# A change to a kernel

A Trainium2 kernel in raw Bass for eight cores. Each change is traced through the code before it is run; then its result is given, and at the end why.

## The inputs

From the reference program:

~~~python
D_MODEL = 1024
BATCH = 8
SEQ = 2048
DEPTH = 1
HEAD_DIM = 64
N_HEADS = 8
N_KV_HEADS = 2
WINDOW = 128
BLOCK = 128
NUM_BUCKETS = 32
MAX_DISTANCE = 128
CONV_CH = 512
CONV_WIDTH = 31
D_FF = int(math.ceil(8 * D_MODEL / 3 / 256) * 256)
Q_COLS = N_HEADS * HEAD_DIM
KV_COLS = N_KV_HEADS * HEAD_DIM
CONV_COLS = 2 * CONV_CH
GATE_COLS = 2 * D_MODEL
IN_COLS = Q_COLS + 2 * KV_COLS + CONV_COLS + GATE_COLS
ALPHA = (2.0 * DEPTH) ** 0.25
BETA = (8.0 * DEPTH) ** -0.25
LN_EPS = 1e-5
NEG_INF = -1e30
kernel_name = "hybrid_gated_conformer_swa_encoder"
def setup_inputs(seed: int = 0) -> dict:
    key = jax.random.key(seed)
    ks = jax.random.split(key, 24)
    f32 = jnp.float32
    nrm = lambda k, shp, s: jax.random.normal(k, shp, f32) * s
    gain = lambda k, shp: 1.0 + nrm(k, shp, 0.02)
    w_in = nrm(ks[1], (DEPTH, D_MODEL, IN_COLS), D_MODEL ** -0.5)
    v0 = Q_COLS + KV_COLS
    w_in = w_in.at[:, :, v0:v0 + KV_COLS].multiply(BETA)
    return {
        "x": jax.random.normal(ks[0], (BATCH, SEQ, D_MODEL), f32),
        "ln_in_g": gain(ks[2], (D_MODEL,)),
        "ln_in_b": nrm(ks[3], (D_MODEL,), 0.02),
        "rel_bias": nrm(ks[4], (NUM_BUCKETS, N_HEADS), 0.1),
        "w_in": w_in,
        "b_gate": nrm(ks[5], (DEPTH, GATE_COLS), 0.02),
        "conv_w": nrm(ks[6], (DEPTH, CONV_WIDTH, CONV_CH), CONV_WIDTH ** -0.5),
        "conv_b": nrm(ks[7], (DEPTH, CONV_CH), 0.02),
        "conv_ln_g": gain(ks[8], (DEPTH, CONV_CH)),
        "conv_ln_b": nrm(ks[9], (DEPTH, CONV_CH), 0.02),
        "w_conv_out": nrm(ks[10], (DEPTH, CONV_CH, D_MODEL), BETA * CONV_CH ** -0.5),
        "w_attn_out": nrm(ks[11], (DEPTH, Q_COLS, D_MODEL), BETA * Q_COLS ** -0.5),
        "sink": nrm(ks[12], (DEPTH, N_HEADS), 0.5),
        "w_out": nrm(ks[13], (DEPTH, D_MODEL, D_MODEL), BETA * D_MODEL ** -0.5),
        "ln1_g": gain(ks[14], (DEPTH, D_MODEL)),
        "ln1_b": nrm(ks[15], (DEPTH, D_MODEL), 0.02),
        "w_gate": nrm(ks[16], (DEPTH, D_MODEL, D_FF), BETA * D_MODEL ** -0.5),
        "w_up": nrm(ks[17], (DEPTH, D_MODEL, D_FF), BETA * D_MODEL ** -0.5),
        "w_down": nrm(ks[18], (DEPTH, D_FF, D_MODEL), BETA * D_FF ** -0.5),
        "ln2_g": gain(ks[19], (DEPTH, D_MODEL)),
        "ln2_b": nrm(ks[20], (DEPTH, D_MODEL), 0.02),
    }
~~~

## The kernel

This version passes the check below. Parts that the changes do not touch are left out, as marked.

~~~python
import numpy as np
import concourse.bass as bass
import concourse.mybir as mybir
from concourse.bass_utils import run_bass_kernel_spmd
F32 = mybir.dt.float32
BF16 = mybir.dt.bfloat16
AF = mybir.ActivationFunctionType
ALU = mybir.AluOpType
S = 2048
D = 1024
NT = S // 128
DFF = 2816
# ... lines 13 to 22 left out
C_SINK = 152
C_SMALL = 160
class _Op:
    __slots__ = ("eng", "fn", "dma", "deps", "sig", "token", "extra")
    def __init__(self, eng, fn, dma):
        self.eng = eng
        self.fn = fn
        self.dma = dma
# ... lines 31 to 34 left out
class Sched:
    ENGS = ("pe", "act", "dve", "pool", "sp")
# ... lines 37 to 51 left out
    def _dep(self, op, o, kind):
        if o is op:
            return
        if o.eng == op.eng and not op.dma and not o.dma:
# ... lines 56 to 60 left out
    def add(self, eng, fn, reads=(), writes=(), dma=False):
        op = _Op(eng, fn, dma)
        for r in reads:
            w = self.lastw.get(r)
            if w is not None:
                self._dep(op, w, "raw")
        for r in writes:
            w = self.lastw.get(r)
            if w is not None:
                self._dep(op, w, "waw")
            for rd in self.readers.get(r, ()):
                self._dep(op, rd, "war")
        touched = set()
        for r in list(reads) + list(writes):
            tn = r[0] if isinstance(r, tuple) else r
            if tn in self.tens:
                touched.add(tn)
        for tn in touched:
            t = self.tens[tn]
            for a in t["aliases"]:
                ta = self.tens[a]
                for o in ta["last"].values():
                    self._dep(op, o, "war")
                for o in ta["dmas"]:
                    self._dep(op, o, "war")
            if dma:
                t["dmas"].append(op)
            else:
                t["last"][eng] = op
        for r in reads:
            self.readers.setdefault(r, []).append(op)
        for r in writes:
            self.lastw[r] = op
            self.readers[r] = []
        self.ops[eng].append(op)
        self.all.append(op)
        if dma:
            self.dmas_since_fence.append(op)
        return op
    def dma(self, eng, fn, reads=(), writes=()):
        return self.add(eng, fn, reads, writes, dma=True)
    def fence(self):
        lasts = []
        for e in self.ENGS:
            for o in reversed(self.ops[e]):
                if not o.dma and o.fn is not None:
# ... lines 107 to 119 left out
    def finalize(self, nc, stack):
# ... lines 121 to 127 left out
        for q in ("sp", "pool"):
            self.slot_sems[q] = [stack.enter_context(nc.semaphore("d_%s%d" % (q, i)))
                                 for i in range(self.NSLOT)]
        for e in self.ENGS:
            cnt = 0
            nd = 0
            for op in self.ops[e]:
                if op.dma:
# ... lines 136 to 144 left out
    def run(self, ename, eng):
        seen = {}
        for op in self.ops[ename]:
# ... lines 148 to 152 left out
                    waits[key] = (sem, val)
            if op.extra is not None:
                sem, val = op.extra
                key = id(sem)
                if key not in waits or waits[key][1] < val:
                    waits[key] = (sem, val)
            for key, (sem, val) in waits.items():
                if seen.get(key, 0) < val:
                    eng.wait_ge(sem, val)
                    seen[key] = val
            if op.fn is None:
                continue
            ins = op.fn(eng)
            if op.dma:
                ins.then_inc(op.token[0], 16)
            elif op.sig:
                ins.then_inc(op.token[0], 1)
def build(debug=False):
    import contextlib
    nc = bass.Bass("TRN2", target_bir_lowering=False)
    def din(name, shape):
        return nc.dram_tensor(name, shape, F32, kind="ExternalInput").ap()
    x_d = din("x", [S, D])
    lnp_d = din("lnp", [128, 6 * D])
# ... lines 177 to 183 stand in the diff
    wco_d = din("wco", [128, 4 * 1024])
    wout_d = din("wout", [128, 8 * 1024])
    wg_d = din("wg", [NFF, 128, 1024])
    wu_d = din("wu", [NFF, 128, 1024])
    wd_d = din("wd", [128, NFF * 1024])
    out_d = nc.dram_tensor("out", [S, D], F32, kind="ExternalOutput").ap()
    dbg = {}
    if debug:
        for nm, shp in (("d_x0T", [128, 8 * S]), ("d_qT", [64, 8 * S]), ("d_kT", [64, 2 * S]),
                        ("d_v", [128, 16 * 128]), ("d_ycin", [128, 4 * S]), ("d_oT", [64, 8 * S]),
                        ("d_mT", [128, 8 * S]), ("d_hT", [128, 8 * S])):
            dbg[nm] = nc.dram_tensor(nm, shp, F32, kind="ExternalOutput").ap()
    sc = Sched()
    names = [0]
    def sb(off, shape, dt, name):
        names[0] += 1
        h = nc.alloc_sbuf_tensor_at("%s_%d" % (name, names[0]), shape, dt, offset=off)
        nbytes = int(np.prod(shape[1:])) * (4 if dt == F32 else 2)
        assert off >= SBUF_BASE and off + nbytes <= SBUF_TOP, (name, off, nbytes)
        sc.register(name, off, nbytes)
        return h, off + ((nbytes + 31) // 32) * 32
    def sbn(off, n, shape, dt, name):
        hs = []
        for i in range(n):
            h, off = sb(off, shape, dt, "%s%d" % (name, i))
            hs.append(h)
# ... lines 210 to 216 stand in the diff
    epsc, o = sb(o, [128, 8], F32, "epsc")
    NST = 8
    stt = []
    for i in range(NST):
        st, o = sb(o, [128, 12], F32, "st%d" % i)
        mv, o = sb(o, [128, 2], F32, "mv%d" % i)
        rs, o = sb(o, [128, 1], F32, "rs%d" % i)
        nm, o = sb(o, [128, 1], F32, "nm%d" % i)
        stt.append((st, mv, rs, nm))
    mvA, o = sb(o, [128, 32], F32, "mvA")
    rsA, o = sb(o, [128, 16], F32, "rsA")
    nmA, o = sb(o, [128, 16], F32, "nmA")
    mvE, o = sbn(o, 2, [128, 8], F32, "mvE")
    rsE, o = sbn(o, 2, [128, 4], F32, "rsE")
    nmE, o = sbn(o, 2, [128, 4], F32, "nmE")
    lnp, o = sb(o, [128, 6 * D], F32, "lnp")
    MT_OFF = o
    mT, o = sb(MT_OFF, [128, 8 * S], BF16, "mT")
    AD_OFF = o
    x0T, o = sb(o, [128, 8 * S], BF16, "x0T")
    ycin, o = sb(o, [128, 4 * S], BF16, "ycin")
    oT, o = sb(o, [128, 8 * S], BF16, "oT")
    wbuf, o = sbn(o, 4, [128, 1024], BF16, "wbuf")
    PH_OFF = o
    ps = nc.alloc_psum_tensor("ps", [128, 4096], F32)
    psb = ps.bitcast(BF16)
    def bank(b):
        return ps[:, b * 512:(b + 1) * 512]
    def bankbf(b):
        return psb[:, b * 1024:(b + 1) * 1024]
    lnv = lnp[:, :].rearrange("p (r d) -> p r d", r=6)
    ln_ctr = [0]
    def ln_stages(src, reg, gi, bi, dst, dst_reg, save=None):
# ... lines 250 to 264 left out
        def L1():
            sc.add("dve", lambda e: e.reciprocal(rs, rs), reads=[rk], writes=[rk])
            sc.add("dve", lambda e: e.scalar_tensor_tensor(nm, mv[:, 0:1], -1.0, rs, ALU.mult, ALU.mult),
                   reads=[mk, rk], writes=[nk])
            sc.add("act", lambda e: e.activation(src, src, AF.Identity, bias=nm, scale=rs),
                   reads=[reg, rk, nk], writes=[reg])
            sc.add("dve", lambda e: e.tensor_tensor(src, src, lnv[:, gi, :], ALU.mult),
                   reads=[reg, "lnp", "lnp2"], writes=[reg])
        def L2():
            sc.add("dve", lambda e: e.tensor_tensor(dst, src, lnv[:, bi, :], ALU.add),
                   reads=[reg, "lnp", "lnp2"], writes=[dst_reg])
        return [L0, L1, L2]
    def cast_load(dst_ap, src_ap, writes, reads=()):
        sc.dma("pool", lambda e: e.dma_start(out=dst_ap, in_=src_ap), reads=reads, writes=writes)
    def dbg_dump(name, src_handle, nparts, ncols):
        if not debug:
            return
        sc.fence()
        for c0 in range(0, ncols, 2048):
            c1 = min(ncols, c0 + 2048)
            sc.dma("pool", lambda e, c0=c0, c1=c1: e.dma_start(out=dbg[name][0:nparts, c0:c1],
                                                              in_=src_handle[0:nparts, c0:c1]))
        sc.fence()
    def load_consts():
        sc.dma("sp", lambda e: e.dma_start(out=small[:, :], in_=small_d), writes=["small"])
        sc.dma("sp", lambda e: e.dma_start(out=lnp[:, 0:2 * D], in_=lnp_d[:, 0:2 * D]), writes=["lnp"])
    def load_consts2():
# ... lines 292 to 298 stand in the diff
    glu, o = sb(o, [128, 4 * 2080], BF16, "glu")
    sig, o = sbn(o, 2, [128, 512], F32, "sig")
    PH2 = o
    NXA = 8
    NXB = 4
    xtA, _ = sbn(AD_OFF + 32768 + 16384, NXA, [128, D], F32, "xtA")
    x0b, _ = sbn(AD_OFF + 32768, NXB, [128, D], BF16, "x0b")
    cwx, _ = sbn(AD_OFF + 32768 + 8192, 4, [128, 1024], BF16, "cw")
    cwt = [(wbuf[i], "wbuf%d" % i) for i in range(4)] + [(cwx[i], "cw%d" % i) for i in range(4)]
    x0Tv = x0T[:, :].rearrange("p (k s) -> p k s", k=8)
    o = MT_OFF
    diag, o = sb(o, [128, 4 * 31 * 128], BF16, "diag")
    assert o <= AD_OFF
    gluv = glu[:, :].rearrange("p (c s) -> p c s", c=4)
    diagv = diag[:, :].rearrange("p (c j m) -> p c j m", c=4, j=31)
    ycv = ycin[:, :].rearrange("p (c s) -> p c s", c=4)
    def transpose_to(srcb, src_reg, dstv, dst_reg, t, pb):
        def f_tr(e):
            ins = None
            for kc in range(8):
                ins = e.transpose(bankbf(pb)[:, kc * 128:(kc + 1) * 128],
                                  srcb[:, kc * 128:(kc + 1) * 128], ident[:, :])
            return ins
        sc.add("pe", f_tr, reads=[src_reg, "ident"], writes=[("ps", pb)])
        sc.add("act", lambda e: e.copy(dstv[:, :, t * 128:(t + 1) * 128],
                                       bankbf(pb)[:, 0:1024].rearrange("p (k c) -> p k c", k=8)),
               reads=[("ps", pb)], writes=[dst_reg])
# ... lines 326 to 335 left out
    def proj_w(wt, wname, c0, c1, tc, pb, prows):
        def f(e):
            ins = None
            w = wt[:, :].rearrange("p (k c) -> p k c", k=8)
            for kc in range(8):
                ins = e.matmul(bank(pb)[0:prows, :], w[:, kc, c0:c1],
                               x0Tv[:, kc, tc * 512:(tc + 1) * 512],
                               start=(kc == 0), stop=(kc == 7))
            return ins
        sc.add("pe", f, reads=[wname] + x0T_regs(tc), writes=[("ps", pb)])
    def proj(slot, c0, c1, tc, pb, prows):
        proj_w(wbuf[slot], "wbuf%d" % slot, c0, c1, tc, pb, prows)
    for cc in range(4):
        sc.add("pool", lambda e, cc=cc: e.memset(gluv[:, cc, 0:15], 0.0), writes=[("glu", cc)])
        sc.add("pool", lambda e, cc=cc: e.memset(gluv[:, cc, 15 + S:30 + S], 0.0), writes=[("glu", cc)])
# ... lines 351 to 359 left out
    def glu_block(tc, ccs=(0, 1, 2, 3)):
        for cc in ccs:
# ... lines 362 to 367 left out
            sc.add("act", lambda e, sg=sg, pbk=pbk: e.activation(sg[:, :], bank(pbk), AF.Sigmoid),
                   reads=[("ps", pbk)], writes=["sig%d" % i2])
            sc.add("dve", lambda e, sg=sg, pa=pa, cc=cc, tc=tc: e.tensor_tensor(
                gluv[:, cc, 15 + tc * 512:15 + (tc + 1) * 512], bank(pa), sg[:, :], ALU.mult),
                reads=[("ps", pa), "sig%d" % i2], writes=[("glu", cc)])
# ... lines 373 to 375 left out
    def a_stage(G):
        for i in range(4):
# ... lines 378 to 385 left out
            sc.dma("sp", lambda e, t=t, xs=xs: e.dma_start(out=xs[:, :], in_=x_d[t * 128:(t + 1) * 128, :]),
# ... lines 387 to 393 left out
    def b_stage(G):
# ... lines 395 to 398 left out
        sc.add("dve", lambda e: e.reciprocal(rsA[:, 4 * G:4 * G + 4], rsA[:, 4 * G:4 * G + 4]),
               reads=[("rsA", t) for t in tl], writes=[("rsA", t) for t in tl])
        sc.add("dve", lambda e: e.scalar_tensor_tensor(
            nmAv[:, 4 * G:4 * G + 4, :], mvAv[:, 4 * G:4 * G + 4, 0:1], -1.0, rsAv[:, 4 * G:4 * G + 4, :],
            ALU.mult, ALU.mult),
            reads=[("mvA", t) for t in tl] + [("rsA", t) for t in tl], writes=[("nmA", t) for t in tl])
    def cF_stage(G, blk=None):
        for i in range(4):
# ... lines 407 to 409 left out
            sc.add("act", lambda e, xs=xs, t=t: e.activation(xs[:, :], xs[:, :], AF.Identity,
                                                             bias=nmA[:, t:t + 1], scale=rsA[:, t:t + 1]),
                   reads=[xn, ("rsA", t), ("nmA", t)], writes=[xn])
        for i in range(4):
# ... lines 414 to 418 left out
            sc.add("dve", lambda e, xs=xs: e.tensor_tensor(xs[:, :], xs[:, :], lnv[:, 0, :], ALU.mult),
# ... lines 420 to 457 left out
    dbg_dump("d_x0T", x0T, 128, 8 * S)
    o = PH2
    dwb, o = sbn(o, 2, [128, 4 * 512], F32, "dwb")
    sq, o = sb(o, [128, 4 * 512], F32, "sq")
    m2b, o = sb(o, [128, 512], F32, "m2b")
    varb, o = sb(o, [128, 512], F32, "varb")
    rstdb, o = sb(o, [128, 512], F32, "rstdb")
    tbuf, o = sbn(o, 2, [128, 512], F32, "tbuf")
    for tc in range(4):
# ... lines 467 to 470 left out
        for cc in range(4):
            pb = 4 + (cc % 2)
            def f_conv(e, cc=cc, tc=tc, pb=pb):
                ins = None
                for j in range(31):
                    ins = e.matmul(bank(pb), diagv[:, cc, j, :],
                                   gluv[:, cc, tc * 512 + j:tc * 512 + j + 512],
                                   start=(j == 0), stop=(j == 30))
                return ins
            sc.add("pe", f_conv, reads=[("glu", cc), ("diag", cc)], writes=[("ps", pb)])
            sc.add("act", lambda e, cc=cc, pb=pb, dv=dv: e.activation(
                dv[:, cc, :], bank(pb), AF.Identity, bias=small[:, C_CONVB + cc:C_CONVB + cc + 1]),
                reads=[("ps", pb), "small"], writes=[(dn, cc)])
            sc.add("act", lambda e, cc=cc, dv=dv, sqv=sqv: e.activation(sqv[:, cc, :], dv[:, cc, :], AF.Square),
                   reads=[(dn, cc)], writes=[("sq", cc)])
        def f_mean(e, dv=dv):
            ins = None
            for cc in range(4):
                ins = e.matmul(bank(6), onesm[:, :], dv[:, cc, :], start=(cc == 0), stop=(cc == 3))
            return ins
        sc.add("pe", f_mean, reads=[(dn, c) for c in range(4)] + ["onesm"], writes=[("ps", 6)])
        def f_ex2(e, sqv=sqv):
            ins = None
            for cc in range(4):
                ins = e.matmul(bank(7), onesm[:, :], sqv[:, cc, :], start=(cc == 0), stop=(cc == 3))
            return ins
        sc.add("pe", f_ex2, reads=[("sq", c) for c in range(4)] + ["onesm"], writes=[("ps", 7)])
        sc.add("act", lambda e: e.activation(m2b[:, :], bank(6), AF.Square), reads=[("ps", 6)], writes=["m2b"])
        sc.add("dve", lambda e: e.tensor_tensor(varb[:, :], bank(7), m2b[:, :], ALU.subtract),
               reads=[("ps", 7), "m2b"], writes=["varb"])
        sc.add("act", lambda e: e.activation(rstdb[:, :], varb[:, :], AF.Sqrt, bias=epsc[:, 0:1]),
               reads=["varb", "epsc"], writes=["rstdb"])
        sc.add("dve", lambda e: e.reciprocal(rstdb[:, :], rstdb[:, :]), reads=["rstdb"], writes=["rstdb"])
        for cc in range(4):
            tb = tbuf[cc % 2]
            tn = "tbuf%d" % (cc % 2)
            sc.add("dve", lambda e, cc=cc, tb=tb, dv=dv: e.tensor_tensor(tb[:, :], dv[:, cc, :], bank(6), ALU.subtract),
                   reads=[(dn, cc), ("ps", 6)], writes=[tn])
            sc.add("dve", lambda e, tb=tb: e.tensor_tensor(tb[:, :], tb[:, :], rstdb[:, :], ALU.mult),
                   reads=[tn, "rstdb"], writes=[tn])
            sc.add("act", lambda e, cc=cc, tc=tc, tb=tb: e.activation(
                ycv[:, cc, tc * 512:(tc + 1) * 512], tb[:, :], AF.Silu,
                bias=small[:, C_CONVLB + cc:C_CONVLB + cc + 1], scale=small[:, C_CONVG + cc:C_CONVG + cc + 1]),
                reads=[tn, "small"], writes=[("ycin", cc)])
    dbg_dump("d_ycin", ycin, 128, 4 * S)
    o = MT_OFF
# ... lines 517 to 560 stand in the diff
        pctr[0] += 1
        return b
    wslots = [load_w(c) for c in range(4)]
    sk_ = None
    for i in range(4):
        s_ = wslots[i]
        if i == 1:
            sk_ = load_w(4)
        if i == 2:
            sv_ = load_w(5)
        for tc in range(4):
            pb = nextbank(0, 4)
# ... lines 573 to 587 stand in the diff
            ins = None
            w = wv(sv_)
            for i in range(4):
                t = 4 * tq + i
                for kc in range(8):
                    ins = e.matmul(bank(pb)[:, i * 128:(i + 1) * 128], x0Tv[:, kc, t * 128:(t + 1) * 128],
                                   w[:, kc, :], start=(kc == 0), stop=(kc == 7))
# ... lines 595 to 601 stand in the diff
    def att_front(n, g):
        jl = [j for j in range(3) if 0 <= n + j - 1 < 16]
# ... lines 604 to 677 stand in the diff
    gab, o = sbn(o, 4, [128, 512], F32, "gab")
    t12, o = sbn(o, 4, [128, 512], F32, "t12")
    waov = wao[:, :].rearrange("p (k c) -> p k c", k=4)
    wcov = wco[:, :].rearrange("p (k c) -> p k c", k=4)
    mTv = mT[:, :].rearrange("p (k s) -> p k s", k=8)
    wout, _ = sb(SBUF_TOP - 16384, [128, 8 * 1024], BF16, "wout")
    woutv = wout[:, :].rearrange("p (k c) -> p k c", k=8)
    assert o <= SBUF_TOP - 16384
    gslots = {0: (load_w(14), load_w(22))}
    for i in range(2):
        cast_load(wao[:, i * 2048:(i + 1) * 2048], wao_d[:, i * 2048:(i + 1) * 2048], ["wao"])
    for i in range(2):
        cast_load(wco[:, i * 2048:(i + 1) * 2048], wco_d[:, i * 2048:(i + 1) * 2048], ["wco"])
    for f in range(8):
        if f + 1 < 8:
            gslots[f + 1] = (load_w(14 + f + 1), load_w(22 + f + 1))
        if 2 <= f <= 5:
            i = f - 2
            cast_load(wout[:, i * 2048:(i + 1) * 2048], wout_d[:, i * 2048:(i + 1) * 2048], ["wout"])
        sga, sgc = gslots[f]
        for tc in range(4):
            i2 = (f * 4 + tc) % 2
            b0, b1, b2, b3 = 4 * i2, 4 * i2 + 1, 4 * i2 + 2, 4 * i2 + 3
            proj(sga, 0, 128, tc, b0, 128)
            proj(sgc, 0, 128, tc, b1, 128)
            def f_ya(e, f=f, tc=tc, b2=b2):
# ... lines 704 to 712 stand in the diff
                for c in range(4):
                    ins = e.matmul(bank(b3), wcov[:, c, f * 128:(f + 1) * 128],
                                   ycv[:, c, tc * 512:(tc + 1) * 512], start=(c == 0), stop=(c == 3))
                return ins
            sc.add("pe", f_yc, reads=["wco"] + [("ycin", c) for c in range(4)], writes=[("ps", b3)])
            ga, gc = gab[2 * i2], gab[2 * i2 + 1]
            t1, t2 = t12[2 * i2], t12[2 * i2 + 1]
            gan, gcn = "gab%d" % (2 * i2), "gab%d" % (2 * i2 + 1)
            t1n, t2n = "t12%d" % (2 * i2), "t12%d" % (2 * i2 + 1)
            sc.add("act", lambda e, ga=ga, b0=b0, f=f: e.activation(
                ga[:, :], bank(b0), AF.Sigmoid, bias=small[:, C_BGATE + f:C_BGATE + f + 1]),
                reads=[("ps", b0), "small"], writes=[gan])
            sc.add("act", lambda e, gc=gc, b1=b1, f=f: e.activation(
                gc[:, :], bank(b1), AF.Sigmoid, bias=small[:, C_BGATE + 8 + f:C_BGATE + 8 + f + 1]),
                reads=[("ps", b1), "small"], writes=[gcn])
            sc.add("dve", lambda e, t1=t1, ga=ga, b2=b2: e.tensor_tensor(t1[:, :], bank(b2), ga[:, :], ALU.mult),
                   reads=[("ps", b2), gan], writes=[t1n])
            sc.add("dve", lambda e, t2=t2, gc=gc, b3=b3: e.tensor_tensor(t2[:, :], bank(b3), gc[:, :], ALU.mult),
                   reads=[("ps", b3), gcn], writes=[t2n])
            sc.add("pool", lambda e, t1=t1, t2=t2, f=f, tc=tc: e.tensor_tensor(
                mTv[:, f, tc * 512:(tc + 1) * 512], t1[:, :], t2[:, :], ALU.add),
                reads=[t1n, t2n], writes=[("mT", 4 * tc + i) for i in range(4)])
    dbg_dump("d_mT", mT, 128, 8 * S)
    o = AD_OFF
    wdn, o = sb(o, [128, NFF * 1024], BF16, "wdn")
    hid, o = sb(o, [128, NFF * 512], BF16, "hid")
    NXE = 8
    xtE, o = sbn(o, NXE, [128, D], F32, "xtE")
    hbb, o = sbn(o, 2, [128, D], BF16, "hbb")
    NZ = 3
    zb, o = sbn(o, NZ, [128, D], F32, "zb")
    sgb, o = sbn(o, 2, [128, 512], F32, "sgb")
    NWE = 6
    wE, o = sbn(o, NWE, [128, 1024], BF16, "wE")
# ... lines 747 to 764 left out
    def s5_schedule(ST):
        sched = {}
        mul_eng = "dve"
# ... lines 768 to 775 left out
        for tl in range(4):
# ... lines 777 to 787 left out
            def s0(t=t, xs=xs, xn=xn):
                sc.dma("sp", lambda e: e.dma_start(out=xs[:, :], in_=x_d[t * 128:(t + 1) * 128, :]), writes=[xn])
            def s1(t=t, xs=xs, xn=xn):
                sc.add("act", lambda e: e.activation(xs[:, :], xs[:, :], AF.Identity,
                                                     bias=nmA[:, t:t + 1], scale=rsA[:, t:t + 1]),
                       reads=[xn, ("rsA", t), ("nmA", t)], writes=[xn])
                sc.add(mul_eng, lambda e: e.tensor_tensor(xs[:, :], xs[:, :], lnv[:, 0, :], ALU.mult),
                       reads=[xn, "lnp"], writes=[xn])
                for half in range(2):
                    pb = half
                    def f_mix(e, half=half, pb=pb):
                        ins = None
                        for kc in range(8):
                            ins = e.matmul(bank(pb), mTv[:, kc, t * 128:(t + 1) * 128],
                                           woutv[:, kc, half * 512:(half + 1) * 512],
                                           start=(kc == 0), stop=(kc == 7))
                        return ins
                    sc.add("pe", f_mix, reads=[("mT", t), "wout"], writes=[("ps", pb)])
            def s2(t=t, tl=tl, xs=xs, xn=xn, st=st, sk=sk):
                sc.add("dve", lambda e: e.tensor_tensor(xs[:, :], xs[:, :], lnv[:, 1, :], ALU.add),
                       reads=[xn, "lnp"], writes=[xn])
                for half in range(2):
                    pb = half
                    sc.add("dve", lambda e, half=half, pb=pb: e.scalar_tensor_tensor(
                        xs[:, half * 512:(half + 1) * 512], xs[:, half * 512:(half + 1) * 512], ALPHA,
                        bank(pb), ALU.mult, ALU.add), reads=[xn, ("ps", pb)], writes=[xn])
# ... lines 814 to 826 left out
        def s_rn():
            sc.add("dve", lambda e: e.reciprocal(rs4[:, :], rs4[:, :]), reads=[rsn], writes=[rsn])
            sc.add("dve", lambda e: e.scalar_tensor_tensor(nm4v, mv4v[:, :, 0:1], -1.0, rs4v, ALU.mult, ALU.mult),
# ... lines 830 to 832 left out
        for tl in range(4):
# ... lines 834 to 840 left out
            def s3(tl=tl, xs=xs, xn=xn):
                sc.add("act", lambda e: e.activation(xs[:, :], xs[:, :], AF.Identity,
                                                     bias=nm4[:, tl:tl + 1], scale=rs4[:, tl:tl + 1]),
                       reads=[xn, rsn, nmn], writes=[xn])
                sc.add(mul_eng, lambda e: e.tensor_tensor(xs[:, :], xs[:, :], lnv[:, 2, :], ALU.mult),
                       reads=[xn, "lnp2"], writes=[xn])
            def s4(xs=xs, xn=xn, hb=hb, hn=hn):
                sc.add("dve", lambda e: e.tensor_tensor(xs[:, :], xs[:, :], lnv[:, 3, :], ALU.add),
                       reads=[xn, "lnp2"], writes=[xn])
                sc.add("act", lambda e: e.copy(hb[:, :], xs[:, :]), reads=[xn], writes=[hn])
# ... lines 851 to 869 left out
    for ST in range(4):
        bgs = s5_schedule(ST + 1) if ST + 1 < 4 else {}
        for ffc in range(NFF):
# ... lines 873 to 877 left out
            for (slot, pb) in ((s0, bg), (s1, bu)):
                def f_gu(e, slot=slot, pb=pb, ST=ST):
                    ins = None
                    w = wE[slot][:, :].rearrange("p (k c) -> p k c", k=8)
                    for kc in range(8):
                        ins = e.matmul(bank(pb), w[:, kc, :], mTv[:, kc, ST * 512:(ST + 1) * 512],
                                       start=(kc == 0), stop=(kc == 7))
                    return ins
                sc.add("pe", f_gu, reads=["wE%d" % slot] + [("mT", 4 * ST + i) for i in range(4)],
                       writes=[("ps", pb)])
            sg = sgb[i2]
            sc.add("act", lambda e, sg=sg, bg=bg: e.activation(sg[:, :], bank(bg), AF.Silu),
                   reads=[("ps", bg)], writes=["sgb%d" % i2])
            sc.add("dve", lambda e, sg=sg, bu=bu, ffc=ffc: e.tensor_tensor(
                hidv[:, ffc, :], bank(bu), sg[:, :], ALU.mult),
                reads=[("ps", bu), "sgb%d" % i2], writes=[("hid", ffc)])
# ... lines 894 to 900 left out
        for it in range(4 + 1):
            if it < 4:
# ... lines 903 to 910 left out
                for half in range(2):
                    pb = 2 * (tl % 2) + half
                    def f_dn(e, tl=tl, half=half, pb=pb):
                        ins = None
                        for k in range(NFF):
                            ins = e.matmul(bank(pb), hidv[:, k, tl * 128:(tl + 1) * 128],
                                           wdnv[:, k, half * 512:(half + 1) * 512],
                                           start=(k == 0), stop=(k == NFF - 1))
                        return ins
                    sc.add("pe", f_dn, reads=[("hid", k) for k in range(NFF)] + [("wdn", i) for i in range(11)],
                           writes=[("ps", pb)])
                    sc.add("dve", lambda e, z=z, hs=hs, half=half, pb=pb: e.scalar_tensor_tensor(
                        z[:, half * 512:(half + 1) * 512], hs[:, half * 512:(half + 1) * 512], ALPHA,
                        bank(pb), ALU.mult, ALU.add), reads=[hsn, ("ps", pb)], writes=[zn])
                zst[tl] = (ln_stages(z[:, :], zn, 4, 5, z[:, :], zn), z, zn, t)
                zst[tl][0][0]()
            if 0 <= it - 1 < 4:
                def fin(tup=zst[it - 1]):
# ... lines 929 to 931 left out
                    sc.dma("sp", lambda e: e.dma_start(out=out_d[t * 128:(t + 1) * 128, :], in_=z[:, :]),
                           reads=[zn])
                if it - 1 == 3 and ST < 3:
                    dn_deferred.append(fin)
                else:
                    fin()
    sc.fence()
    if debug:
        dbg_dump("d_hT", mT, 128, 8 * S)
    with contextlib.ExitStack() as stack:
        sc.finalize(nc, stack)
        with nc.Block() as block:
            @block.tensor
            def _(e):
                sc.run("pe", e)
            @block.scalar
            def _(e):
                sc.run("act", e)
            @block.vector
            def _(e):
                sc.run("dve", e)
            @block.gpsimd
            def _(e):
                sc.run("pool", e)
            @block.sync
            def _(e):
# ... lines 958 to 964 stand in the diff
    ret = (rel > 0).astype(np.int32) * nb
    n = np.abs(rel)
    max_exact = nb // 2
    large = max_exact + (np.log(np.maximum(n, 1) / max_exact)
                         / np.log(MAX_DISTANCE / max_exact) * (nb - max_exact)).astype(np.int32)
    large = np.minimum(large, nb - 1)
    return (ret + np.where(n < max_exact, n, large)).astype(np.int32)
def _kchunk(w, ncols_chunk):
    K, C = w.shape
    nk = K // 128
    nch = C // ncols_chunk
    a = w.reshape(nk, 128, nch, ncols_chunk).transpose(2, 1, 0, 3)
    return np.ascontiguousarray(a.reshape(nch, 128, nk * ncols_chunk))
def _krows(w):
    K, C = w.shape
    nk = K // 128
    return np.ascontiguousarray(w.reshape(nk, 128, C).transpose(1, 0, 2).reshape(128, nk * C))
def prepare(inputs):
    f = lambda a: np.asarray(a, dtype=np.float32)
    shared = {}
    rep = lambda v: np.broadcast_to(f(v).reshape(1, -1), (128, f(v).size))
# ... lines 986 to 992 stand in the diff
    small[:, C_CONVW:C_CONVW + 124] = cw.T.reshape(4, 128, 31).transpose(1, 0, 2).reshape(128, 124)
# ... lines 994 to 1000 stand in the diff
    dg[pidx, :, :, pidx] = cw.T.reshape(4, 128, 31).transpose(1, 0, 2)
    shared["diagw"] = np.ascontiguousarray(dg.reshape(128, 4 * 31 * 128))
# ... lines 1003 to 1019 stand in the diff
    shared["wu"] = _kchunk(f(inputs["w_up"][0]), 128)
    shared["wd"] = _krows(f(inputs["w_down"][0]))
    x = f(inputs["x"])
    in_maps = []
    for c in range(8):
        m = dict(shared)
        m["x"] = np.ascontiguousarray(x[c])
        in_maps.append(m)
    return in_maps
_NC_CACHE = {}
def kernel(**inputs):
    in_maps = prepare(inputs)
    if "nc" not in _NC_CACHE:
        _NC_CACHE["nc"] = build(False)
    nc = _NC_CACHE["nc"]
    res = run_bass_kernel_spmd(nc, in_maps, core_ids=list(range(8)))
    out = np.stack([np.asarray(r["out"], dtype=np.float32).reshape(S, D) for r in res.results], axis=0)
    return out
~~~

## The check

Each version is built for the chip and then run in the instruction-level simulator with its race detector on. The run must end, and the outputs must be finite and agree with the reference within bounds. A version can fail by a data race, a semaphore race, a deadlock, NaN or inf, wrong values, a read of memory that it has not written, or a refusal by the build. The simulator fills memory that was never written with NaN and refuses most reads of bytes that still belong to an earlier tile.

## Change 1, to the kernel above

~~~diff
--- before.py
+++ after.py
@@ -177,7 +177,6 @@
     win_d = din("win", [30, 128, 1024])
     small_d = din("small", [128, C_SMALL])
     bias_d = din("biasT", [3, 128, 1024])
-    mask_d = din("mask", [3, 128, 1024])
     ident_d = din("ident", [128, 128])
     diag_d = din("diagw", [128, 4 * 31 * 128])
     wao_d = din("wao", [128, 4 * 1024])
@@ -210,7 +209,6 @@
         return hs, off
     o = SBUF_BASE
     ident, o = sb(o, [128, 128], BF16, "ident")
-    ones_bf, o = sb(o, [128, 64], BF16, "ones_bf")
     onesm, o = sb(o, [128, 128], F32, "onesm")
     small, o = sb(o, [128, C_SMALL], F32, "small")
     esink, o = sb(o, [128, 8], F32, "esink")
@@ -292,7 +290,6 @@
         sc.dma("sp", lambda e: e.dma_start(out=lnp[:, 2 * D:4 * D], in_=lnp_d[:, 2 * D:4 * D]), writes=["lnp2"])
         sc.dma("sp", lambda e: e.dma_start(out=lnp[:, 4 * D:6 * D], in_=lnp_d[:, 4 * D:6 * D]), writes=["lnp2"])
     cast_load(ident[:, :], ident_d, ["ident"])
-    sc.add("dve", lambda e: e.memset(ones_bf[:, :], 1.0), writes=["ones_bf"])
     sc.add("dve", lambda e: e.memset(onesm[:, :], 1.0 / 512.0), writes=["onesm"])
     sc.add("dve", lambda e: e.memset(epsc[:, :], EPS), writes=["epsc"])
     o = PH_OFF
@@ -517,44 +514,26 @@
     qT, o = sb(o, [128, 8 * S], BF16, "qT")
     assert o <= AD_OFF
     o = PH_OFF
-    kT, o = sb(o, [128, 2 * S], BF16, "kT")
-    vsb, o = sb(o, [128, 16 * 128], BF16, "v")
-    expb, o = sb(o, [128, 3 * 1024], F32, "expb")
-    bstage, o = sb(o, [128, 1024], F32, "bstage")
-    mstage, o = sb(o, [128, 1024], F32, "mstage")
-    esf, o = sb(o, [128, 1024], F32, "esf")
+    kz, o = sb(o, [128, 2 * S], BF16, "kz")
+    vones, o = sb(o, [128, 16 * 130], BF16, "v")
+    biast, o = sb(o, [128, 3 * 1024], F32, "biast")
     NE = 3
     Eb, o = sbn(o, NE, [128, 512], F32, "E")
-    NP = 9
+    NP = 12
     pTb, o = sbn(o, NP, [128, 512], BF16, "pT")
-    trb, o = sbn(o, 2, [128, 512], F32, "tr")
-    esh, o = sb(o, [128, 1024], BF16, "esh")
-    esl, o = sb(o, [128, 1024], BF16, "esl")
-    qTv = qT[:, :].rearrange("p (h s) -> p h s", h=8)
-    qT4 = qT[:, :].rearrange("p (a b s) -> p a b s", a=2, b=4)
-    oT5 = oT[:, :].rearrange("p (g i a s) -> p g a i s", g=2, i=2, a=2)
-    oTce = oT[:, :].rearrange("p (c e s) -> p c e s", c=4, e=2)
-    kTv = kT[:, :].rearrange("p (g s) -> p g s", g=2)
-    vv = vsb[:, :].rearrange("p (t c) -> p t c", t=16)
-    oTv = oT[:, :].rearrange("p (h s) -> p h s", h=8)
-    esfv = esf[:, :].rearrange("p (h q) -> p h q", h=8)
-    expbv = expb[:, :].rearrange("p (j c) -> p j c", j=3)
-    sc.add("act", lambda e: e.activation(esink[0:64, :], small[0:64, C_SINK:C_SINK + 8], AF.Exp),
+    obf, o = sbn(o, 2, [128, 512], BF16, "obf")
+    rden, o = sbn(o, 4, [128, 4], F32, "rden")
+    qTv = qT[:, 0:4 * S].rearrange("p (h s) -> p h s", h=4)
+    oTv = oT[:, 0:4 * S].rearrange("p (h s) -> p h s", h=4)
+    kzv = kz[:, :].rearrange("p (g s) -> p g s", g=2)
+    vv = vones[:, :].rearrange("p (t g c) -> p t g c", t=16, g=2)
+    biasv = biast[:, :].rearrange("p (j c) -> p j c", j=3)
+    sc.add("act", lambda e: e.activation(esink[:, :], small[:, C_SINK:C_SINK + 8], AF.Exp),
            reads=["small"], writes=["esink"])
-    sc.add("pool", lambda e: e.memset(esf[0:64, :], 0.0), writes=["esf"])
-    for h in range(8):
-        sc.add("dve", lambda e, h=h: e.tensor_scalar(esfv[0:64, h, :], esfv[0:64, h, :], esink[0:64, h:h + 1],
-                                                      None, ALU.add), reads=["esf", "esink"], writes=["esf"])
-    sc.add("dve", lambda e: e.tensor_copy(esh[0:1, :], esf[0:1, :]), reads=["esf"], writes=["esh"])
-    sc.add("dve", lambda e: e.tensor_tensor(esf[0:1, :], esf[0:1, :], esh[0:1, :], ALU.subtract),
-           reads=["esf", "esh"], writes=["esf"])
-    sc.add("dve", lambda e: e.tensor_copy(esl[0:1, :], esf[0:1, :]), reads=["esf"], writes=["esl"])
+    sc.add("pool", lambda e: e.memset(kz[:, :], 0.0), writes=[("kz", 0), ("kz", 1)])
+    sc.add("pool", lambda e: e.memset(vones[:, :], 1.0), writes=[("v", i) for i in range(4)])
     for j in range(3):
-        sc.dma("sp", lambda e, j=j: e.dma_start(out=bstage[:, :], in_=bias_d[j]), writes=["bstage"])
-        sc.dma("sp", lambda e, j=j: e.dma_start(out=mstage[:, :], in_=mask_d[j]), writes=["mstage"])
-        sc.add("act", lambda e: e.activation(bstage[:, :], bstage[:, :], AF.Exp), reads=["bstage"], writes=["bstage"])
-        sc.add("dve", lambda e, j=j: e.tensor_tensor(expbv[:, j, :], bstage[:, :], mstage[:, :], ALU.mult),
-               reads=["bstage", "mstage"], writes=["expb"])
+        sc.dma("sp", lambda e, j=j: e.dma_start(out=biasv[:, j, :], in_=bias_d[j]), writes=["biast"])
     pctr = [0]
     def nextbank(lo, n):
         b = lo + pctr[0] % n
@@ -573,15 +552,13 @@
             proj(s_, 0, 128, tc, pb, 128)
             sc.add("act", lambda e, i=i, tc=tc, pb=pb: e.copy(qTv[:, i, tc * 512:(tc + 1) * 512], bank(pb)),
                    reads=[("ps", pb)], writes=[("qT", i)])
-        sc.dma("sp", lambda e, i=i: e.dma_start(out=qTv[0:64, 4 + i, :], in_=qTv[64:128, i, :]),
-               reads=[("qT", i)], writes=[("qT", 4 + i)])
     for tc in range(4):
         pb = nextbank(0, 4)
         proj(sk_, 0, 128, tc, pb, 128)
-        sc.add("act", lambda e, tc=tc, pb=pb: e.copy(kTv[:, 0, tc * 512:(tc + 1) * 512], bank(pb)),
-               reads=[("ps", pb)], writes=[("kT", 0)])
-    sc.dma("sp", lambda e: e.dma_start(out=kTv[0:64, 1, :], in_=kTv[64:128, 0, :]),
-           reads=[("kT", 0)], writes=[("kT", 1)])
+        for g in range(2):
+            sc.add("act", lambda e, tc=tc, pb=pb, g=g: e.copy(
+                kzv[64 * g:64 * g + 64, g, tc * 512:(tc + 1) * 512], bank(pb)[64 * g:64 * g + 64, :]),
+                reads=[("ps", pb)], writes=[("kz", g)])
     for tq in range(4):
         pb = nextbank(0, 4)
         def f_v(e, tq=tq, pb=pb):
@@ -595,7 +572,7 @@
             return ins
         sc.add("pe", f_v, reads=["wbuf%d" % sv_] + x0T_regs(tq), writes=[("ps", pb)])
         sc.add("act", lambda e, tq=tq, pb=pb: e.copy(
-            vv[:, 4 * tq:4 * tq + 4, :], bank(pb).rearrange("p (t c) -> p t c", t=4)),
+            vv[:, 4 * tq:4 * tq + 4, :, 0:64], bank(pb).rearrange("p (t g c) -> p t g c", t=4, g=2)),
             reads=[("ps", pb)], writes=[("v", tq)])
     ectr = [0]
     pctr2 = [0]
@@ -604,74 +581,67 @@
         pts = []
         for j in jl:
             kb = n + j - 1
-            pb = nextbank(0, 4)
-            sc.add("pe", lambda e, g=g, kb=kb, n=n, pb=pb: e.matmul(
-                bank(pb).rearrange("p (a b q) -> p a b q", a=2, b=2),
-                kTv[0:64, g, kb * 128:(kb + 1) * 128],
-                qT4[0:64, :, 2 * g:2 * g + 2, n * 128:(n + 1) * 128], start=True, stop=True),
-                reads=[("kT", g)] + [("qT", sl) for sl in (2 * g, 2 * g + 1, 4 + 2 * g, 5 + 2 * g)],
-                writes=[("ps", pb)])
+            pb = ectr[0] % 3
             ei = ectr[0] % NE
             ectr[0] += 1
+            sc.add("pe", lambda e, g=g, kb=kb, n=n, pb=pb: e.matmul(
+                bank(pb).rearrange("p (i q) -> p i q", i=4),
+                kzv[:, g, kb * 128:(kb + 1) * 128],
+                qTv[:, :, n * 128:(n + 1) * 128], start=True, stop=True),
+                reads=[("kz", g)] + [("qT", i) for i in range(4)], writes=[("ps", pb)])
             Et = Eb[ei]
-            sc.add("act", lambda e, Et=Et, pb=pb: e.activation(Et[:, :], bank(pb), AF.Exp, scale=0.125),
-                   reads=[("ps", pb)], writes=["E%d" % ei])
+            sc.add("dve", lambda e, Et=Et, pb=pb, j=j, g=g: e.scalar_tensor_tensor(
+                Et[:, :], bank(pb), 0.125, biasv[:, j, g * 512:(g + 1) * 512], ALU.mult, ALU.add),
+                reads=[("ps", pb), "biast"], writes=["E%d" % ei])
             pi = pctr2[0] % NP
             pctr2[0] += 1
             pt = pTb[pi]
-            mul_eng = "pool" if (pctr2[0] % 3 == 2) else "dve"
-            sc.add(mul_eng, lambda e, Et=Et, pt=pt, j=j, g=g: e.tensor_tensor(
-                pt[:, :], Et[:, :], expbv[:, j, g * 512:(g + 1) * 512], ALU.mult),
-                reads=["E%d" % ei, "expb"], writes=["pT%d" % pi])
+            sc.add("act", lambda e, Et=Et, pt=pt: e.activation(pt[:, :], Et[:, :], AF.Exp),
+                   reads=["E%d" % ei], writes=["pT%d" % pi])
             pts.append((pi, pt, kb))
         return pts
     def att_back(n, g, pts):
         u = n * 2 + g
-        ob = 4 + u % 2
-        db = 6 + u % 2
+        ob = 4 + u % 4
+        ov = bank(ob)[:, 0:260].rearrange("p (i c) -> p i c", i=4)
+        ot = obf[n % 2][:, :].rearrange("p (i g c) -> p i g c", i=4, g=2)
+        on = "obf%d" % (n % 2)
+        rd = rden[u % 4]
+        rn = "rden%d" % (u % 4)
         def f_pv(e):
             ins = None
-            for idx, (pi, pt, kb) in enumerate(pts):
-                ins = e.matmul(bank(ob)[0:64, :], vv[:, kb, g * 64:(g + 1) * 64], pt[:, :],
-                               start=(idx == 0), stop=(idx == len(pts) - 1))
+            for i in range(4):
+                for idx, (pi, pt, kb) in enumerate(pts):
+                    ins = e.matmul(ov[:, i, :], pt[:, i * 128:(i + 1) * 128], vv[:, kb, g, :],
+                                   start=(idx == 0), stop=(idx == len(pts) - 1))
             return ins
         sc.add("pe", f_pv, reads=["pT%d" % p[0] for p in pts] + [("v", p[2] // 4) for p in pts],
                writes=[("ps", ob)])
-        def f_den(e):
-            for idx, (pi, pt, kb) in enumerate(pts):
-                e.matmul(bank(db)[0:64, :], ones_bf[:, 0:64], pt[:, :], start=(idx == 0), stop=False)
-            e.matmul(bank(db)[0:64, :], ones_bf[0:1, 0:64], esh[0:1, g * 512:(g + 1) * 512],
-                     start=False, stop=False)
-            return e.matmul(bank(db)[0:64, :], ones_bf[0:1, 0:64], esl[0:1, g * 512:(g + 1) * 512],
-                            start=False, stop=True)
-        sc.add("pe", f_den, reads=["pT%d" % p[0] for p in pts] + ["ones_bf", "esh", "esl"], writes=[("ps", db)])
-        ti = u % 2
-        tr = trb[ti]
-        tn = "tr%d" % ti
-        sc.add("act", lambda e: e.activation(tr[0:64, :], bank(db)[0:64, :], AF.Ln),
-               reads=[("ps", db)], writes=[tn])
-        sc.add("act", lambda e: e.activation(tr[0:64, :], tr[0:64, :], AF.Exp, scale=-1.0),
-               reads=[tn], writes=[tn])
+        sc.add("dve", lambda e: e.tensor_tensor(rd[:, :], ov[:, :, 64], esink[:, 4 * g:4 * g + 4], ALU.add),
+               reads=[("ps", ob), "esink"], writes=[rn])
+        sc.add("dve", lambda e: e.reciprocal(rd[:, :], rd[:, :]), reads=[rn], writes=[rn])
         sc.add("dve", lambda e: e.tensor_tensor(
-            oT5[0:64, g, :, :, n * 128:(n + 1) * 128],
-            bank(ob)[0:64, :].rearrange("p (a i q) -> p a i q", a=2, i=2),
-            tr[0:64, :].rearrange("p (a i q) -> p a i q", a=2, i=2), ALU.mult),
-            reads=[("ps", ob), tn], writes=[("oT", n)])
-        if g == 1 and n % 4 == 3:
-            tc = n // 4
-            sc.dma("sp", lambda e, tc=tc: e.dma_start(out=oTce[64:128, :, 0, tc * 512:(tc + 1) * 512],
-                                                       in_=oTce[0:64, :, 1, tc * 512:(tc + 1) * 512]),
-                   reads=[("oT", 4 * tc + i) for i in range(4)], writes=[("oT2", tc)])
+            ot[:, :, g, :], ov[:, :, 0:64],
+            rd[:, :].rearrange("p (i o) -> p i o", o=1).broadcast_to([128, 4, 64]), ALU.mult),
+            reads=[("ps", ob), rn], writes=[on])
+        if g == 1:
+            ob_t = obf[n % 2]
+            def f_tr(e):
+                ins = None
+                for i in range(4):
+                    ins = e.transpose(bankbf(3)[:, i * 128:(i + 1) * 128],
+                                      ob_t[:, i * 128:(i + 1) * 128], ident[:, :])
+                return ins
+            sc.add("pe", f_tr, reads=[on, "ident"], writes=[("ps", 3)])
+            sc.add("act", lambda e: e.copy(oTv[:, :, n * 128:(n + 1) * 128],
+                                           bankbf(3)[:, 0:512].rearrange("p (i q) -> p i q", i=4)),
+                   reads=[("ps", 3)], writes=[("oT", n)])
     units = [(n, g) for n in range(16) for g in range(2)]
     fr = {0: att_front(*units[0]), 1: att_front(*units[1])}
     for i, (n, g) in enumerate(units):
         if i + 2 < len(units):
             fr[i + 2] = att_front(*units[i + 2])
         att_back(n, g, fr.pop(i))
-    dbg_dump("d_qT", qT, 64, 8 * S)
-    dbg_dump("d_kT", kT, 64, 2 * S)
-    dbg_dump("d_v", vsb, 128, 16 * 128)
-    dbg_dump("d_oT", oT, 64, 8 * S)
     o = PH_OFF
     wao, o = sb(o, [128, 4 * 1024], BF16, "wao")
     wco, o = sb(o, [128, 4 * 1024], BF16, "wco")
@@ -704,9 +674,9 @@
                 ins = None
                 for c in range(4):
                     ins = e.matmul(bank(b2), waov[:, c, f * 128:(f + 1) * 128],
-                                   oTv[:, 2 * c, tc * 512:(tc + 1) * 512], start=(c == 0), stop=(c == 3))
+                                   oTv[:, c, tc * 512:(tc + 1) * 512], start=(c == 0), stop=(c == 3))
                 return ins
-            sc.add("pe", f_ya, reads=["wao", ("oT2", tc)] + [("oT", 4 * tc + i) for i in range(4)],
+            sc.add("pe", f_ya, reads=["wao"] + [("oT", 4 * tc + i) for i in range(4)],
                    writes=[("ps", b2)])
             def f_yc(e, f=f, tc=tc, b3=b3):
                 ins = None
@@ -958,7 +928,8 @@
                 sc.run("sp", e)
     return nc
 NUM_BUCKETS = 32
-HEAD_PERM = [0, 2, 1, 3, 4, 6, 5, 7]
+PAIR_ROWS = np.concatenate([np.r_[i * 64:(i + 1) * 64, (4 + i) * 64:(5 + i) * 64] for i in range(4)])
+MASKED = -1e30
 MAX_DISTANCE = 128
 def _t5_buckets(rel):
     nb = NUM_BUCKETS // 2
@@ -986,7 +957,8 @@
     shared["lnp"] = np.ascontiguousarray(np.concatenate(
         [rep(inputs["ln_in_g"]), rep(inputs["ln_in_b"]), rep(inputs["ln1_g"][0]), rep(inputs["ln1_b"][0]),
          rep(inputs["ln2_g"][0]), rep(inputs["ln2_b"][0])], axis=1))
-    shared["win"] = _kchunk(f(inputs["w_in"][0]), 128)
+    w_in = f(inputs["w_in"][0])
+    shared["win"] = _kchunk(np.concatenate([w_in[:, PAIR_ROWS], w_in[:, 512:]], axis=1), 128)
     small = np.zeros((128, C_SMALL), np.float32)
     small[:, C_BGATE:C_BGATE + 16] = f(inputs["b_gate"][0]).reshape(16, 128).T
     cw = f(inputs["conv_w"][0])
@@ -994,7 +966,7 @@
     small[:, C_CONVB:C_CONVB + 4] = f(inputs["conv_b"][0]).reshape(4, 128).T
     small[:, C_CONVG:C_CONVG + 4] = f(inputs["conv_ln_g"][0]).reshape(4, 128).T
     small[:, C_CONVLB:C_CONVLB + 4] = f(inputs["conv_ln_b"][0]).reshape(4, 128).T
-    small[:, C_SINK:C_SINK + 8] = f(inputs["sink"][0])[HEAD_PERM].reshape(1, 8)
+    small[:, C_SINK:C_SINK + 8] = f(inputs["sink"][0]).reshape(1, 8)
     shared["small"] = small
     dg = np.zeros((128, 4, 31, 128), np.float32)
     pidx = np.arange(128)
@@ -1003,17 +975,14 @@
     k = np.arange(128)[:, None]
     q = np.arange(128)[None, :]
     rb = f(inputs["rel_bias"])
-    biasT = np.zeros((3, 128, 8, 128), np.float32)
-    mask = np.zeros((3, 128, 8, 128), np.float32)
+    biasT = np.full((3, 128, 8, 128), MASKED, np.float32)
     for j in range(3):
         rel = j * 128 + k - 128 - q
-        bk = _t5_buckets(rel)
-        biasT[j] = rb[bk].transpose(0, 2, 1)[:, HEAD_PERM, :]
-        mask[j] = (np.abs(rel) <= 128).astype(np.float32)[:, None, :]
+        inside = (np.abs(rel) <= 128)[:, None, :]
+        np.copyto(biasT[j], rb[_t5_buckets(rel)].transpose(0, 2, 1), where=inside)
     shared["biasT"] = np.ascontiguousarray(biasT.reshape(3, 128, 1024))
-    shared["mask"] = np.ascontiguousarray(mask.reshape(3, 128, 1024))
     shared["ident"] = np.eye(128, dtype=np.float32)
-    shared["wao"] = _krows(f(inputs["w_attn_out"][0]))
+    shared["wao"] = _krows(f(inputs["w_attn_out"][0])[PAIR_ROWS])
     shared["wco"] = _krows(f(inputs["w_conv_out"][0]))
     shared["wout"] = _krows(f(inputs["w_out"][0]))
     shared["wg"] = _kchunk(f(inputs["w_gate"][0]), 128)
~~~

### Trace

1. The hunks in order.
 - `mask_d` and `ones_bf` with its memset go; resident offsets fall by 128 bytes.
 - The attention buffers at `PH_OFF` become `kz`, `vones` (registered as "v"), `biast`, 3 `E`, 12 `pT`, 2 `obf`, 4 `rden`. `esink` is computed on all 128 partitions; there are Pool memsets of `kz` and `vones` and three `biast` DMAs.
 - The q and k relocation DMAs go; K is copied by two ACT copies per `tc`; V is copied into 64 of each 65 columns.
 - `att_front` uses banks 0 to 2, a DVE scale-and-bias and an ACT Exp. `att_back` uses banks 4 to 7 with queries on partitions, and transposes in bank 3.
 - `f_ya` reads `oTv[:, c]` and drops the "oT2" read.
 - Host: `PAIR_ROWS` and `MASKED` come in; `HEAD_PERM` and `mask` go.

2. Removed names. `ones_bf` was read only in `f_den`, which is gone. `mask_d` was read only into `mstage`, gone too. "oT2" was written by the removed DMA and its one printed reader is edited. The debug dumps are deleted, while `kernel` calls `build(False)`. No printed reader of a removed name remains.

3. Space. Old phase bytes: 8192 + 4096 + 12288 + 3·4096 + 6144 + 9216 + 4096 + 2·2048 = 60416. New: 8192 + 4160 + 12288 + 6144 + 12288 + 2048 + 128 = 45248. The phase shrinks, so the space closes.

4. Is the head layout consistent? Entry i of `PAIR_ROWS` is columns of head i, then head 4+i. Projection chunk 0 thus gives head 0 on partitions 0–63 and head 4 on 64–127; chunk 3 gives heads 3 and 7. Chunk 4 holds K at columns 512–639, with kv head 0 on rows 0–63 and kv head 1 on rows 64–127. `kzv[64 * g:64 * g + 64, g, ...]` keeps kv head g on its own rows and zeros on the others. For g=1, i=2 the 128-row contraction gives head 6 against kv head 1 plus exact zeros. That is head 4g+i with kv head g, the grouping of four heads per kv head.

5. Who writes the zero half of `kz`, and is it before PE? The Pool memset writes ("kz",0) and ("kz",1). The first ACT copy of each g finds that memset as `lastw` and takes a waw dependency across engines. PE reads ("kz",g), whose `lastw` is the last ACT copy, issued after the copy that waited for Pool. The ordering is transitive: memset, ACT copy, PE. ACT is strict FIFO by the Trainium skill's TensorE page. PE's wait is on an ACT completion count that follows the waited copy.

6. The ones column. `vones` is 16·130 elements, so `c` is 65. The memset writes all four ("v", i), and the ACT copy of quarter `tq` writes only 0:64 under ("v", tq) after its waw. Tile kb=0 reads ("v",0); kb=7 reads ("v",1); kb=15 reads ("v",3). Element 64 stays 1.0. The source view, 512 columns as t=4, g=2, c=64, matches the destination [128,4,2,64].

7. Could the Pool memsets hit live convolution buffers? "kz" and "v" touch tensors at `PH_OFF`, where `glu`, `sig` and others lay. `add` takes dependencies on `ta["last"].values()` and `ta["dmas"]` of every alias, covering each other engine's last user. The `biast` DMAs take the same path. Each `biast` DMA also writes the same name, so the next waits for it, and DVE's wait for the third covers all three. This closes on the alias loop.

8. Front, by hand. Unit (0,0) has j = 1, 2: banks 0, 1, E 0, 1, pT 0, 1. Unit (0,1): banks 2, 0; pT 2, 3. Unit (1,0) has three: banks 1, 2, 0; pT 4, 5, 6. Reusing bank 0 takes a war on the DVE reader; reusing E takes a war on the ACT Exp. Up to three fronts are live, at most 9 pT tiles against 12, so a tile is never reassigned before its `f_pv` has been recorded. At the last units (15,0) and (15,1), j = 0, 1 only. Dependencies always point to earlier recorded operations, so these changes add no cycle.

9. Operands of the front. Stationary `kzv` is 128×128, moving `qTv[:, :, n*128:...]` is [128,4,128] = 512 columns, and the output is one bank. `scalar_tensor_tensor` has one PSUM tensor and one SBUF tensor and writes fp32 SBUF, within the one-PSUM-input rule of the PSUM page of the Trainium skill. Bias column g·512 + i·128 + q is head 4g+i, the matmul's order.

10. Does -1e30 cause trouble? `0.125*s - 1e30` is finite in fp32, and Exp far negative goes to 0. On the host `inside` is (128,1,128), broadcast over (128,8,128); the bias array is k, h, q after `transpose(0, 2, 1)`. Each query has its own key at j=1, and `esink` is positive, so the denominator is above zero.

11. `f_pv`. For i=0..3 the output columns are 65i to 65i+64, the last 259, inside 512. All idx of one i run before the next i. Does `start` for i=1 destroy i=0? Per the Trainium skill's PSUM page, the flag clears bits over the bank × quadrants and not data. Group 0 is already finished and never accumulates again, so its sums stay. Output offset 260 bytes is a multiple of 4. Lhs `pt[:, i*128...]` puts queries on output partitions, correct for `vv` as moving operand.

12. Denominator. `ov[:, :, 64]` is [128,4] with step 65; `esink[:, 4g:4g+4]` is in natural order, matching the unpermuted `sink`, and host rows are filled by broadcast on all partitions. `rd` goes sum, reciprocal, multiply, with "rden" named in reads or writes each time. The body of the same-engine dependency rule is left out; the names handed to it are complete. The multiply gives [128,4,64] in each operand. `broadcast_to` is not shown elsewhere; its existence cannot be settled from the lines, and a step of 0 on a read is otherwise an ordinary pattern.

13. Bank sharing. Banks 4 to 7 rotate by u: unit 0 takes 4, unit 3 takes 7, unit 4 takes 4 after war on both DVE readers. Bank 3 is last used by projections under ("ps",3), then only by `f_tr` and its ACT copy. No two engines are left unordered on a bank.

14. `obf`. Column i·128 + g·64 + c. For n=0 both g write "obf0"; `f_tr` runs at g=1 after both, the later DVE write having followed the earlier. n=2, g=0 waits for the transpose by war. Transposing block i puts head i on rows 0–63 and 4+i on 64–127. Outputs are 128 bf16 elements, an even, aligned run. The ACT copy fills all 128 rows of `oTv[:, i, n block]`.

15. `f_ya`. `waov[:, c]` is rows 128c.. of `w_attn_out[PAIR_ROWS]`, heads c and 4+c, matching `oTv[:, c]`. The reads name ("oT", 4tc..4tc+3), all written by the ACT copies. Later `mT` writes over `qT` go through the alias loop.

16. Weighing. No fault appears in layout, order or space. The riskiest new access is PE's read of the zero half of `kz` and of the ones column, closed by the waw from the ACT copies to the memsets. What remains is the unseen `broadcast_to` form and the builder's view of it. The forecast is that the version passes.

Verdict before the run: it passes the check (chance of passing: 87 in 100).

### Result

The version passed the check. It also gave the right result on a Trainium2 chip.

## Why change 1 passed

A near version failed with a data race:

~~~text
RaceCondition: Single-core race (core 0)
WRITE(wco_110_152) without proper synchronization with prior op READ(vones_86_128) which is PE instruction #1698, but this WRITE is only synchronized with PE instructions through #1688. The current op is SDMA packets on SWDGE queue 0 (qPoolDynamic) engines 0,1,2,3,4,5,6,7,8,9,10,11,12,13,14,15 (#35 on engine 0).
Prior Instruction I-2098 :  PE Matmult out=[dt.float32@ps_set+2755:[[4096, 128], [1, 65]]] in=[dt.bfloat16@vones_86_128_set+1755:[[2080, 128], [1, 65]], dt.bfloat16@pT1_92_134_set+384:[[512, 128], [1, 128]]] start_tensor_calc=True stop_tensor_calc=False tile_size=(128, 128) tile_position=(0, 0) 
[cut]
~~~

From that version to this one:

~~~diff
--- before.py
+++ after.py
@@ -516,5 +516,5 @@
     o = PH_OFF
     kz, o = sb(o, [128, 2 * S], BF16, "kz")
-    vones, o = sb(o, [128, 16 * 130], BF16, "vones")
+    vones, o = sb(o, [128, 16 * 130], BF16, "v")
     biast, o = sb(o, [128, 3 * 1024], F32, "biast")
     NE = 3
~~~

The weakest place is the memory handover after attention. From `PH_OFF`, `kz` takes 8192 bytes and `vones` the next 4160. Later `wao` takes 8192 and `wco` the next 8192, so `wco` lies over `vones`.

The rule is in the code: `add` finds the tensor by `tn = r[0]` and skips it unless `tn in self.tens`. The value matmuls read `("v", p[2] // 4)`, and this version registers the buffer as "v". PE's last read is therefore recorded, and the `wco` load waits for it through the alias loop.

The near version registered "vones" and kept the ("v", ...) regions, so those reads were never recorded for the buffer. Its message names a `wco` write against a PE read of `vones`. Offset 1755 is 13·130 + 65: key tile 13, g = 1. PSUM offset 2755 is 5·512 + 3·65: bank 5, i = 3. That fits unit (14,1), the tenth of its 12 value matmuls, and #1688 + 10 = #1698. Likely #1688 is the last score matmul of unit (15,1), recorded just before; waits through `kz` and `biast` reach no further. The memset at entry was likely still covered by the preceding Pool memset of `kz`, whose name matched `glu` aliases.

The trace in hindsight. Step 7 decided it: it used the registered name "v" and the alias loop, but only at the entry to the phase. The exit, where `wco` replaces `vones`, was never traced; step 15 names only `mT` over `qT`.

Step 2, "The debug dumps are deleted": four of eight are; `d_x0T`, `d_ycin`, `d_mT` and `d_hT` stay.

Step 13, "then only by `f_tr` and its ACT copy": the gate stage (`b3` is 3 when `i2` is 0) and the down projection also use bank 3, ordered by ("ps", 3).

Step 12 left `broadcast_to` open; the build and both runs settle it. It also left the same-engine rule unseen. Step 16 ranks the memset ordering as riskiest, above the real one.

To carry over. When a buffer managed by a hand-written dependency tracker is replaced, compare its registered name with the name in every read and write region, and trace both what it overwrites and what later overwrites it.
